# A change to a kernel

A Trainium2 kernel in raw Bass. Each change is traced through the code before it is run; then its result is given, and at the end why.

## The inputs

From the reference program:

~~~python
D_MODEL = 1024
BATCH = 1
SEQ = 256
DEPTH = 4
DEC_BATCH = 8
DEC_SEQ = 8
PAST_LEN = 2048
PAGE_SIZE = 128
N_MIXERS = 3
N_SGU_LAYERS = (DEPTH + 2) // 3
N_RET_LAYERS = (DEPTH + 1) // 3
N_GLA_LAYERS = DEPTH // 3
SGU_CHUNK = 128
SGU_WIDTH = D_MODEL
SGU_GROUPS = 4
RET_HEADS = 4
RET_DK = D_MODEL // RET_HEADS
RET_DV = 2 * D_MODEL // RET_HEADS
RET_CHUNK = 128
ROPE_BASE = 10000.0
GLA_HEADS = 4
GLA_DK = D_MODEL // 2 // GLA_HEADS
GLA_DV = D_MODEL // GLA_HEADS
GLA_GATE_RANK = 16
GLA_TAU = 16.0
GLA_CHUNK = 64
PEER_HEADS = 8
PEER_NKEYS = 128
PEER_EXPERTS = PEER_NKEYS * PEER_NKEYS
PEER_QDIM = 256
PEER_TOPK = 16
PEER_BLOCK = 256
DN_ALPHA = (2.0 * DEPTH) ** 0.25
DN_BETA = (8.0 * DEPTH) ** -0.25
LN_EPS = 1e-5
kernel_name = 'hybrid_sgu_retnet_gla_peer_step'
F32 = jnp.float32
~~~

The reference program's inputs, by name, type and shape:

~~~text
x_prompt: float32 [1, 256, 1024]
x_sample: float32 [8, 8, 1024]
state_ret: float32 [1, 8, 4, 256, 512]
state_gla: float32 [1, 8, 4, 128, 256]
sgu_w_in: float32 [2, 1024, 2048]
sgu_b_in: float32 [2, 2048]
sgu_v_g: float32 [2, 1024]
sgu_v_b: float32 [2, 1024]
sgu_w_s: float32 [2, 4, 128, 128]
sgu_b_s: float32 [2, 4, 128]
sgu_w_out: float32 [2, 1024, 1024]
ret_w_in: float32 [1, 1024, 6144]
ret_gn_g: float32 [1, 2048]
ret_w_out: float32 [1, 2048, 1024]
gla_w_in: float32 [1, 1024, 3088]
gla_w_a2: float32 [1, 16, 512]
gla_b_a: float32 [1, 512]
gla_rms_g: float32 [1, 256]
gla_w_out: float32 [1, 1024, 1024]
peer_w_q: float32 [4, 1024, 2048]
peer_keys_a: float32 [4, 128, 128]
peer_keys_b: float32 [4, 128, 128]
peer_u: float32 [4, 16384, 1024]
peer_v: float32 [4, 16384, 1024]
ln_g: float32 [4, 2, 1024]
ln_b: float32 [4, 2, 1024]
~~~

## The kernel

This version passes the check below. Parts that the changes do not touch are left out, as marked.

~~~python
from collections import namedtuple
import math
from contextlib import ExitStack, contextmanager
import numpy as np
import concourse.bass as bass
from concourse import mybir
F32 = mybir.dt.float32
F16 = mybir.dt.float16
U32 = mybir.dt.uint32
ALU = mybir.AluOpType
ACT = mybir.ActivationFunctionType
AX = mybir.AxisListType.X
D = 1024
KT = D // 128
PROMPT, NB, LS = 256, 8, 8
SAMPLE = NB * LS
T = PROMPT + SAMPLE
ROWS = [128, 128, SAMPLE]
TILES = [(0, 128), (128, 128), (256, SAMPLE)]
DEPTH = 4
PAST = 2048
H = 4
EPS = 1e-5
ALPHA = (2.0 * DEPTH) ** 0.25
# ... lines 25 to 39 stand in the diff
Job = namedtuple("Job", "col kind dest func bias scale width")
Side = namedtuple("Side", "signals load mask biases scalar vector tensor store")
Norm = namedtuple("Norm", "centre scaled squares deviation high sums offset")
# ... lines 43 to 45 left out
def shape_constants():
# ... lines 47 to 68 left out
    for i, (t0, n) in enumerate(TILES):
# ... lines 70 to 78 left out
    rows = np.ones((128, 1), f)
    return {
# ... lines 81 to 89 left out
        "c_levels": np.ascontiguousarray(np.stack(levels).astype(f).transpose(1, 0, 2)),
        "c_start": (rows * start[None]).astype(f),
        "c_dec": (rows[:, None] * dec[None]).astype(f),
# ... lines 93 to 98 stand in the diff
    def phase(*names):
        handles = [nc.alloc_semaphore(f"{n}_{nc.next_id()}") for n in names]
        with nc.Block() as block:
# ... lines 102 to 104 left out
    def linker(eng, sem):
        n = [0]
        def link(ins):
            n[0] += 1
            ins.then_inc(sem, 1)
            eng.wait_ge(sem, n[0])
        return link
    root = ExitStack()
    def sb(name, shape, dt=F32, ctx=root):
        return ctx.enter_context(nc.sbuf_tensor(f"{name}_{nc.next_id()}", shape, dt))
    ps = root.enter_context(nc.psum_tensor("ps", [128, 8, 512], F32))
    x_T = sb("x_T", [128, KT, T])
# ... lines 117 to 119 left out
    ident = sb("ident", [128, 128])
    mean_w = sb("mean_w", [128, 128])
    ln_T = sb("ln_T", [128, 2, DEPTH, 2, KT])
    ones = sb("ones", [1, 128])
    w_ones = sb("w_ones", [1, 128])
    eps = sb("eps", [128, 1])
# ... lines 126 to 131 stand in the diff
        pieces = [(i, t0, r, q) for i, (t0, r) in enumerate(TILES) for q in range(KT // 4)]
        def turned(n, r):
            return ps[:, n % 2, :].rearrange("p (j t) -> p j t", j=4)[:, :, 0:r]
        @block.sync
        def _(sp):
            sp.dma_start(ident[:], io["c_ident"]).then_inc(s.loaded, 16)
            sp.dma_start(x_tok[:, 0:2, :], io["x_prompt"].rearrange("b (i p) d -> p (b i) d", p=128)
                         ).then_inc(s.loaded, 16)
            sp.dma_start(x_tok[0:SAMPLE, 2, :], io["x_sample"].rearrange("b l d -> (b l) d")
                         ).then_inc(s.loaded, 16)
            sp.dma_start(ones[:], io["c_ones"]).then_inc(s.ln, 16)
# ... lines 143 to 146 left out
        def _(dve):
# ... lines 148 to 152 left out
            for n, (i, t0, r, q) in enumerate(pieces):
                dve.wait_ge(s.hi, n + 1)
                at = (slice(None), slice(4 * q, 4 * q + 4), slice(t0, t0 + r))
                nc.vector.tensor_tensor(x_lo[at], turned(n, r), x_hi[at], ALU.subtract).then_inc(s.tp_used, 1)
        @block.tensor
        def _(pe):
            pe.wait_ge(s.loaded, 48)
            for n, (i, t0, r, q) in enumerate(pieces):
                if n >= 2:
                    pe.wait_ge(s.tp_used, n - 1)
# ... lines 163 to 168 left out
            nc.tensor.transpose(ps[:, 2, 0:128], ln_rows[:], ident[:]).then_inc(s.tp, 1)
        @block.scalar
        def _(act):
            for n, (i, t0, r, q) in enumerate(pieces):
                at = (slice(None), slice(4 * q, 4 * q + 4), slice(t0, t0 + r))
                act.wait_ge(s.tp, n + 1)
                nc.scalar.copy(x_T[at], turned(n, r))
                nc.scalar.copy(x_hi[at], turned(n, r)).then_inc(s.hi, 1)
            act.wait_ge(s.tp, len(pieces) + 1)
            nc.scalar.copy(ln_T[:].rearrange("p m l w k -> p (m l w k)"), ps[:, 2, 0:128])
    def norm(layer, which, y_scale, sq, sd):
        def gain(k):
# ... lines 181 to 183 left out
        def centre(dve, s):
            for e in range(2):
# ... lines 186 to 190 left out
                nc.vector.scalar_tensor_tensor(out=x_T[:, f, PROMPT:T], in0=x_T[:, f, PROMPT:T],
                                               scalar=ALPHA * y_scale,
                                               in1=ps[:, 4, 256 * e:256 * e + 256].rearrange("p (b t) -> p b t", b=4),
                                               op0=ALU.mult, op1=ALU.add).then_inc(s.n_sum, 1)
            dve.wait_ge(s.n_mean, 1)
            for m in range(KT // 2):
                two = x_T[:, 2 * m:2 * m + 2, :]
                mean = ps[:, 5, 0:T].rearrange("p (o t) -> p o t", o=1).to_broadcast([128, 2, T])
                nc.vector.tensor_tensor(two, two, mean, ALU.subtract).then_inc(s.n_cen, 1)
# ... lines 200 to 221 left out
        def high(act, s, dst=x_hi):
            for k in range(KT):
                act.wait_ge(s.n_w, k + 1)
                nc.scalar.activation(dst[:, k, :], x_T[:, k, :], ACT.Identity, bias=shift(k)).then_inc(s.n_hi, 1)
# ... lines 226 to 236 left out
        def offset(pool, s):
            pool.wait_ge(s.n_lo, KT)
            nc.gpsimd.tensor_tensor(x_T[:], x_T[:], ln_T[:, 1, layer, which, :].rearrange("p (k o) -> p k o", o=1)
                                    .to_broadcast([128, KT, T]), ALU.add).then_inc(s.n_x, 1)
# ... lines 241 to 243 left out
    def project_in(w, jobs, layer, side=None, spaced=False):
# ... lines 245 to 252 left out
        with ExitStack() as ctx, phase(*arrivals, "w_hi", "w_lo", "lo_pool", "scaled", "pad", "out", "out_used",
                                       *NORM_SIGNALS, *(side.signals if side else ())) as (block, s):
            nm = None
            if layer:
                sq = sb("sq", [128, KT, T], ctx=ctx)
                sd = sb("sd", [128, T], ctx=ctx)
                nm = norm_of_experts(layer - 1, sq, sd)
# ... lines 260 to 263 left out
            w_hi = sb("w_hi", [128, 2, KT, GROUP], F16, ctx=ctx)
            w_lo = sb("w_lo", [128, 2, KT, GROUP], F16, ctx=ctx)
# ... lines 266 to 289 left out
            def _(pool):
                if nm:
                    for m in range(2, PARTS):
                        at = (slice(None), 0, tiles_of(m), slice(0, jobs[0].width))
# ... lines 294 to 416 left out
    def job(col, kind, dest, func=None, bias=None, scale=1.0, width=GROUP):
# ... lines 418 to 423 left out
            w_hi = sb("w_hi", [128, 4, D], F16, ctx=ctx)
            w_lo = sb("w_lo", [128, 4, D], F16, ctx=ctx)
# ... lines 426 to 584 left out
    def recurrent(kd, width, chunks, att, qc, qm, kp, km, dec, v, gate_T, gain, centre, s_in, state_in, state_out_p,
# ... lines 586 to 596 left out
        at = {u: n for n, u in enumerate(units)}
        et = width // 128
        with ExitStack() as ctx, phase(*(f"in{m}" for m in range(S0)), *(f"o{m}" for m in range(S1)), "first", "p_out", "kv",
# ... lines 600 to 714 left out
            def _(dve):
# ... lines 716 to 740 left out
                def moments(h):
# ... lines 742 to 750 left out
                    else:
                        link(nc.vector.tensor_tensor(ms[:, h, :], mv[:, h, :, 0], mv[:, h, :, 0], ALU.mult))
                        ins = nc.vector.tensor_tensor(ms[:, h, :], ms[:, h, :], mv[:, h, :, 1], ALU.add)
                    ins.then_inc(s.var, 1)
                def factors(h):
                    dve.wait_ge(s.std, h + 1)
                    ins = nc.vector.reciprocal(rs[:, h, :], sd[:, h, :])
                    if centre:
                        link(ins)
                        ins = nc.vector.scalar_tensor_tensor(out=off[:, h, :], in0=mv[:, h, :, 0], scalar=-1.0,
# ... lines 761 to 891 left out
                gain = sb("gain", [128, 16], ctx=ctx)
# ... lines 893 to 978 left out
    def gla(j, layer):
        with ExitStack() as cg:
# ... lines 981 to 983 left out
            with ExitStack() as ctx:
# ... lines 985 to 992 left out
                gain = sb("gain", [128, 8], ctx=ctx)
                with ExitStack() as cq:
# ... lines 995 to 1005 left out
                    with phase("loaded", "step", "z", "z_sb", "az", "ez", "l1", "cum", "dif", "mag", "ex", "lev", "sc",
# ... lines 1007 to 1036 left out
                        def _(pe):
# ... lines 1038 to 1042 left out
                            for n, (lv, i) in enumerate(units):
                                t0, r = TILES[i]
# ... lines 1045 to 1065 left out
                        def _(act):
# ... lines 1067 to 1076 left out
                            for lv in range(1, LEVELS):
# ... lines 1078 to 1083 left out
                                nc.scalar.activation(ex[:, p], dif[:, p], ACT.Exp, scale=-1.0 / 16).then_inc(s.ex, 1)
# ... lines 1085 to 1087 left out
                            nc.scalar.activation(ex[:, p], dif[:, p], ACT.Exp, scale=-1.0 / 16).then_inc(s.ex, 1)
                            act.wait_ge(s.ex, LEVELS - 1)
                            nc.scalar.activation(dif[:, 1 - p], cum[:], ACT.Exp, scale=1.0 / 16).then_inc(s.ex, 1)
# ... lines 1091 to 1102 left out
                        def _(dve):
                            link = linker(dve, s.step)
# ... lines 1105 to 1116 left out
                            def spread(lv):
                                size = 2 ** lv
                                a = cum[:].rearrange("p h (n c) -> p (h n) c", c=size)
                                o = dif[:, lv % 2].rearrange("p h (n c) -> p (h n) c", c=size)
                                mid = a[:, :, size // 2 - 1:size // 2].to_broadcast([128, H * T // size, size])
                                nc.vector.tensor_tensor(o, a, mid, ALU.subtract).then_inc(s.dif, 1)
                            def spread_last():
# ... lines 1124 to 1129 left out
                                for h in range(H):
                                    a = cum[:, h, PROMPT:T].rearrange("p (n c) -> p n c", c=LS)
                                    ins = nc.vector.tensor_tensor(o[:, h, PROMPT:T].rearrange("p (n c) -> p n c", c=LS),
# ... lines 1133 to 1135 left out
                            def gather(lv):
                                for n, (l2, i) in enumerate(units):
                                    if l2 != lv:
                                        continue
                                    t0, r = TILES[i]
# ... lines 1141 to 1189 left out
                recurrent(1, 256, [(0, 0, 64), (0, 64, 128), (1, 0, 64), (1, 64, 128)], att, qc,
                          qm[:].rearrange("p h k g j r -> p h k g (j r)"), kp, km, dec, v, g_T, gain, False, s_in,
                          io["state_gla"][j], out[4][j], out[5][j], io["gla_w_out"][j], w_slots)
            project_out(io["gla_w_out"][j], g_T, 8, layer, w_slots)
# ... lines 1194 to 1252 stand in the diff
                if len(shape) == 1:
                    return flat
                return flat.rearrange(f"p ({' '.join(names)}) -> p {' '.join(names)}",
                                      **dict(zip(names[1:], shape[1:])))
            def words(*shape):
                n = math.prod(shape)
                taken[0] += n
                return folded(behind[:, taken[0] - n:taken[0]], shape)
# ... lines 1261 to 1267 left out
            cand = words(2, PK, PK)
            cand2 = words(2, PK, PK)
            hot_ij = halves(4, PK, PK)
            pick = words(9, PH, PK)
            keys = words(2, NK)
            keys_no = words(NK)
# ... lines 1274 to 1276 left out
            best = words(2, PK)
            ci = words(2, PK).bitcast(U32)
            ij = words(4, PK).bitcast(U32)
# ... lines 1280 to 1286 stand in the diff
            def heads_of(i):
                return slice(0, per_row(i) * PH // 2)
            def lo_ready(eng, n):
                if by_pool(n):
                    eng.wait_ge(s.lo_pool, pool_count[n] + 1)
                else:
# ... lines 1293 to 1310 stand in the diff
                    if kind == "q":
                        src = query_block(layer, c)
                    elif kind == "u":
                        src = io["peer_uT"][layer * NK + c]
                    else:
                        src = io["peer_v"][layer * NK + c].rearrange("e (k d) -> e k d", d=128)
                    sp.dma_start(raw[:, n % RING], src).then_inc(raw_sem[n % RING], 16)
# ... lines 1318 to 1324 stand in the diff
            def _(act):
                def high(n):
                    p = n % RING
                    if n >= RING:
                        act.wait_ge(raw_sem[p], 16 * (n // RING))
                    if by_pool(n):
                        nc.scalar.activation(raw[:, p], raw[:, p], ACT.Copy, scale=scale_of(n)).then_inc(s.scaled, 1)
                        act.wait_ge(s.scaled, pool_count[n] + 1)
                    if n >= RING:
                        act.wait_ge(s.blk, n - RING + 1)
                    if by_pool(n):
                        nc.scalar.copy(b_hi[:, p], raw[:, p]).then_inc(s.hi, 1)
# ... lines 1337 to 1362 stand in the diff
                        act.wait_ge(s.sc, m + 1)
                        n = 2 * per_row(i)
                        nc.scalar.copy(sc[:, m, 0:n],
                                       ps[:, score_bank(m), 0:NK * n].rearrange("p (e n) -> p e n", e=n)
                                       ).then_inc(s.sc_sb, 1)
                def exponentials():
                    for i in range(3):
                        gate = pick[:, 3 * i + 2, heads_of(i)]
                        act.wait_ge(s.shift, 3 * (PH // 2 - 1) + i + 1)
# ... lines 1372 to 1383 stand in the diff
                nm.squares(act, s)
                high(2)
                nm.deviation(act, s)
                nm.high(act, s)
                for n in range(total):
                    kind = order[n][0]
                    if kind == "q":
                        query(n)
                    if n == first_u + EXP_AT:
# ... lines 1393 to 1407 stand in the diff
                        p = n % RING
                        pool.wait_ge(s.hi, n + 1)
                        nc.gpsimd.tensor_tensor(b_lo[:, p], raw[:, p], b_hi[:, p], ALU.subtract
                                                ).then_inc(s.lo_pool, 1)
            @block.tensor
            def _(pe):
                def feature_block(n, bank):
                    p = n % RING
                    dst = ps[:, bank, 0:T]
                    pe.wait_ge(s.hi, n + 1)
                    for k in range(KT):
                        if n == 0:
                            pe.wait_ge(s.n_lo, k + 1)
                        nc.tensor.matmul(dst, b_hi[:, p, k, :], x_hi[:, k, :], start=(k == 0), stop=False)
                        nc.tensor.matmul(dst, b_hi[:, p, k, :], x_lo[:, k, :], start=False, stop=False)
                    lo_ready(pe, n)
                    for k in range(KT):
                        last = nc.tensor.matmul(dst, b_lo[:, p, k, :], x_hi[:, k, :], start=False,
# ... lines 1426 to 1450 stand in the diff
                        if m >= 6:
                            pe.wait_ge(s.sc_sb, m - 5)
                        for e in range(4):
                            row, col = (0, NK * e) if i < 2 else (SAMPLE * (e // 2), NK * (e % 2))
                            last = nc.tensor.matmul(ps[row:row + r, score_bank(m), col:col + NK],
                                                    q_T[:, 4 * g + e, t0:t0 + r], keys[:, e % 2, :], start=True,
# ... lines 1457 to 1486 stand in the diff
                    kind, c = order[n]
                    if kind == "q":
                        if n >= 2:
# ... lines 1490 to 1509 stand in the diff
                def low(n):
                    p = n % RING
                    dve.wait_ge(s.hi, n + 1)
                    nc.vector.scalar_tensor_tensor(out=b_lo[:, p].rearrange("p k e -> p (k e)"),
# ... lines 1514 to 1523 stand in the diff
                        last = nc.vector.max(out=v_of(jj)[:, 0:8], in_=src(jj))
                    link(last)
                    for jj in range(n):
# ... lines 1527 to 1538 left out
                def choose(g, i):
# ... lines 1540 to 1560 left out
                    ids = idf[:, 0:2 * nh].rearrange("p (h n) k -> p h n k", n=2)
                    for n in range(2):
                        rows = [128, nh * PK, PK]
# ... lines 1564 to 1573 left out
                    for n in range(2):
                        nc.vector.tensor_reduce(pick[:, 3 * i + n, heads], hot_ij[:, 2 * n:2 * n + nh], AX, ALU.add)
# ... lines 1576 to 1610 stand in the diff
                    for i in range(3):
# ... lines 1612 to 1631 stand in the diff
            yield_layers[layer % 3](layer // 3, layer)
            peer(layer)
        with ExitStack() as ctx, phase(*NORM_SIGNALS, "tp", "out0", "out1", "stored") as (block, s):
# ... lines 1635 to 1637 left out
            nm = norm_of_experts(DEPTH - 1, sq, sd)
# ... lines 1639 to 1649 left out
            def _(act):
# ... lines 1651 to 1653 left out
                for i in range(3):
                    act.wait_ge(s.tp, 1 + i)
                    nc.scalar.copy(*half_of(i, 0)).then_inc(s.out0, 1)
# ... lines 1657 to 1667 left out
            def _(sp):
                for i in range(3):
                    sp.wait_ge(s.out0, i + 1)
                    sp.wait_ge(s.out1, i + 1)
                    dst = out[0][0, 128 * i:128 * i + 128, :] if i < 2 else out[1].rearrange("b l d -> (b l) d")
                    sp.dma_start(dst, y_tok[0:ROWS[i], i, :]).then_inc(s.stored, 16)
# ... lines 1674 to 1678 left out
def kernel(**inputs):
# ... lines 1680 to 1695 left out
    io = {n[3:]: nc.dram_tensor(n, v.shape, mybir.dt.from_np(v.dtype), kind="ExternalInput").ap()
# ... lines 1697 to 1701 left out
~~~

## The check

Each version is built for the chip and then run in the instruction-level simulator with its race detector on. The run must end, and the outputs must be finite and agree with the reference within bounds. A version can fail by a data race, a semaphore race, a deadlock, NaN or inf, wrong values, a read of memory that it has not written, or a refusal by the build. The simulator fills memory that was never written with NaN and refuses most reads of bytes that still belong to an earlier tile.

## Change 1, to the kernel above

~~~diff
--- before.py
+++ after.py
@@ -25,15 +25,17 @@
 GROUP = 512
 LEVELS = 7
 PH, PK, NK = 8, 16, 128
-HALF = NK // 2
 RING = 3
-REUSE = 4
 ORDER = (2, 0, 1)
 GT = 8
-GROUPS = T // GT
-CHOOSE_AT = 72
+GROUPS = PROMPT // GT
+CHOOSE_AT = 67
 POOL_TO = 72
 EXP_AT, TURN_AT, LISTS_AT = 50, 51, 53
+GATES_AT = 56
+PICKS = PH * PK * SAMPLE // 128
+CHUNK = 16
+BUFS = 6
 U_SCALE, V_SCALE, G_SCALE = 64.0, 16.0, 16.0
 W_SCALE = 64.0
 LOWEST = -3.0e38
@@ -93,6 +95,8 @@
         "c_ident": np.eye(128, dtype=f),
         "c_iota": (rows * np.arange(NK)[None]).astype(f),
         "c_ones": np.ones((1, 128), f),
+        "c_tok": (np.arange(128) % SAMPLE).astype(f)[:, None],
+        "c_pair": (V_SCALE * (np.arange(128)[:, None] % SAMPLE == np.arange(SAMPLE)[None, :])).astype(f),
     }
 def build(nc, io, out):
     @contextmanager
@@ -126,6 +130,7 @@
     warm = sb("warm", [128, 1])
     y_eps = sb("y_eps", [128, 2])
     x_spill = nc.dram_tensor("x_spill", [128, KT, T], F32, kind="Internal").ap()
+    h_dram = nc.dram_tensor("h_dram", [128, NK, SAMPLE], F32, kind="Internal").ap()
     with ExitStack() as start_ctx, phase("loaded", "ln", "tp", "tp_used", "hi") as (block, s):
         x_tok = sb("x_tok", [128, 3, D], ctx=start_ctx)
         ln_rows = sb("ln_rows", [128, 128], ctx=start_ctx)
@@ -1194,59 +1199,72 @@
     def query_block(layer, n):
         return io["peer_w_q"][layer][:, NK * n:NK * n + NK].rearrange("(k p) n -> p k n", p=128)
     def peer(layer):
-        order = [("q", n) for n in range(2 * PH)]
-        order += [("u", c) for c in range(HALF)] + [("u", c) for c in range(HALF + REUSE, NK)]
-        for k in range(REUSE):
-            order += [("v", HALF - REUSE + k), ("u", HALF + k)]
-        order += [("v", c) for c in range(HALF - REUSE)] + [("v", c) for c in range(HALF, NK)]
+        order = [("q", n) for n in range(2 * PH)] + [("u", c) for c in range(NK)] + [("v", c) for c in range(NK)]
         total = len(order)
-        first_u, last_u = 2 * PH, order.index(("u", HALF + REUSE - 1))
-        u_order = [c for kind, c in order if kind == "u"]
-        v_order = [c for kind, c in order if kind == "v"]
-        def slot(c):
-            return c if c < HALF else c - REUSE
+        first_u, first_v = 2 * PH, 2 * PH + NK
         def by_pool(n):
-            return n < POOL_TO
+            if n < POOL_TO:
+                return True
+            return (n - POOL_TO) % 2 == 0 if n < first_v else (n - first_v) % 4 == 3
         pool_count = [sum(by_pool(m) for m in range(n)) for n in range(total + 1)]
-        start_1, start_2 = first_u + HALF, last_u + 1
-        after = {}
-        for j in range(GROUPS):
-            after.setdefault(start_1 + j * 56 // GROUPS, []).append(j)
-            after.setdefault(start_2 + j * 56 // GROUPS, []).append(GROUPS + j)
-        G_BANKS = ((7, 0, 1), (7, 5, 6))
-        SCORE_BANKS = (0, 1, 2, 3, 4, 7)
-        H_BANK = 5
+        after = {first_u + GATES_AT + 2 * j: j for j in range(GROUPS)}
+        made = [GATES_AT + 2 * j + 1 for j in range(GROUPS)]
+        first_gated = made[0]
+        G_BANKS = (0, 2, 6)
+        SCORE_BANKS = (0, 1, 2, 3, 6, 7)
+        H_BANK = 4
         score_after = {4 * g + 5: g for g in range(PH // 2)}
-        slots = NK - REUSE
+        elem_at = {first_v + 5 + q: q for q in range(PICKS)}
+        add_at = {first_v + 16 + q * 27 // 16: q for q in range(PICKS)}
+        row_at = {n + 1: q + BUFS for n, q in add_at.items() if q + BUFS < PICKS}
+        def gated(c):
+            return GT * sum(m <= c for m in made)
         def score_bank(m):
             return SCORE_BANKS[m % 6]
-        def group_bank(j):
-            return G_BANKS[j // GROUPS][j % 3]
+        def group(j):
+            return ps[:, G_BANKS[j % 3]:G_BANKS[j % 3] + 2, :].rearrange("p b (t a) -> p (b t) a", a=NK)
         with ExitStack() as ctx, phase("raw0", "raw1", "raw2", "scaled", "hi", "lo_pool", "lo_vec", "blk", "q_used",
                                        "gelu", "loaded", "sc", "sc_sb", "step", "shift", "exp", "ready", "tp", "tp_used",
                                        "gates", "low", "eq", "hot", "grp", "mult", "w_hi", "w_lo", "spill",
+                                       "rest", "gated", "ids", "acc", "gain", "h_out0", "h_out1",
+                                       *(f"el{m}" for m in range(PICKS // 8)), *(f"row{m}" for m in range(BUFS)),
                                        *NORM_SIGNALS) as (block, s):
-            acts = sb("acts", [128, slots, T], ctx=ctx)
+            acts = sb("acts", [128, NK, PROMPT], ctx=ctx)
             b_hi = sb("b_hi", [128, RING, KT, 128], F16, ctx=ctx)
             b_lo = sb("b_lo", [128, RING, KT, 128], F16, ctx=ctx)
-            w_hi = sb("w_hi", [128, RING, T], F16, ctx=ctx)
-            w_lo = sb("w_lo", [128, RING, T], F16, ctx=ctx)
+            w_hi = sb("w_hi", [128, RING, PROMPT], F16, ctx=ctx)
+            w_lo = sb("w_lo", [128, RING, PROMPT], F16, ctx=ctx)
             iota = sb("iota", [128, NK, 2], F16, ctx=ctx)
-            lists_T = sb("lists_T", [128, 3, T], F16, ctx=ctx)
+            lists_T = sb("lists_T", [128, 3, PROMPT], F16, ctx=ctx)
+            fresh = sb("fresh", [128, RING, PROMPT], ctx=ctx)
+            stage = sb("stage", [128, 2, CHUNK, SAMPLE], ctx=ctx)
+            own = sb("own", [128, 2, D], ctx=ctx)
+            acc = sb("acc", [128, D], ctx=ctx)
+            ids_row = sb("ids_row", [128, PICKS], U32, ctx=ctx)
+            ids_el = sb("ids_el", [128, PICKS], U32, ctx=ctx)
+            gate_s = sb("gate_s", [128, PICKS], ctx=ctx)
+            h_s = sb("h_s", [128, PICKS], ctx=ctx)
+            pair = sb("pair", [128, SAMPLE], ctx=ctx)
+            tok = sb("tok", [128, 1], ctx=ctx)
             raw_sem = (s.raw0, s.raw1, s.raw2)
-            nm = norm(layer, 0, W_SCALE, acts[:, HALF:HALF + KT, :], acts[:, HALF - 1, :])
-            spare = x_T[:].rearrange("p k t -> p (k t)").bitcast(F16)
-            used = [0]
-            def half_words(n):
-                used[0] += n
-                return spare[:, used[0] - n:used[0]]
-            ea_T = half_words(T)
+            h_out = (s.h_out0, s.h_out1)
+            el_sem = (s.el0, s.el1, s.el2, s.el3, s.el4, s.el5, s.el6, s.el7)
+            row_sem = (s.row0, s.row1, s.row2, s.row3, s.row4, s.row5)
+            flat = acts[:].rearrange("p a t -> p (a t)")
+            nm = norm(layer, 0, W_SCALE, flat[:, 0:KT * T].rearrange("p (k t) -> p k t", k=KT),
+                      flat[:, KT * T:(KT + 1) * T])
+            x_flat = x_T[:].rearrange("p k t -> p (k t)")
+            spare, own_half = x_flat.bitcast(F16), own[:].rearrange("p b d -> p (b d)").bitcast(F16)
+            ea_T = spare[:, 0:PROMPT]
             eb_T, gh_T, gl_T = (lists_T[:, m, :] for m in range(3))
-            hot_b = half_words(2 * GT * NK).rearrange("p (g t k e) -> p g t k e", g=2, t=GT // 2, e=2)
-            hot = half_words(GT * HALF).rearrange("p (t k e) -> p t k e", t=GT // 2, e=2)
-            hot_hi = half_words(2 * GT * HALF).rearrange("p (g t k e) -> p g t k e", g=2, t=GT // 2, e=2)
-            hot_lo = half_words(2 * GT * HALF).rearrange("p (g t k e) -> p g t k e", g=2, t=GT // 2, e=2)
-            behind = acts[:, CHOOSE_AT:slots, :].rearrange("p a t -> p (a t)")
+            def one_hots(flat_half, n):
+                return flat_half.rearrange("p (g t k e) -> p g t k e", g=n, t=GT // 2, e=2)
+            hot_b = one_hots(spare[:, PROMPT:PROMPT + 2 * GT * NK], 2)
+            hot = one_hots(spare[:, PROMPT + 2 * GT * NK:PROMPT + 3 * GT * NK], 1)[:, 0]
+            hot_hi, hot_lo = (one_hots(own_half[:, 2 * GT * NK * m:2 * GT * NK * (m + 1)], 2) for m in range(2))
+            rows = [own[:, 0, :], own[:, 1, :], x_flat[:, 0:D], x_flat[:, D:2 * D]]
+            rows += [stage[:, m].rearrange("p c t -> p (c t)") for m in range(2)]
+            behind = acts[:, CHOOSE_AT:NK, :].rearrange("p a t -> p (a t)")
             taken = [0]
             def folded(flat, shape):
                 names = "abc"[:len(shape)]
@@ -1280,7 +1298,7 @@
             ijf = halves(4, PK)
             tot = words(3, PH)
             inv = words(3, PH)
-            gt_T = words(T)
+            gt_T = words(PROMPT)
             dsts = (ea_T, eb_T, gt_T)
             def per_row(i):
                 return 2 if i < 2 else 1
@@ -1293,18 +1311,18 @@
                     eng.wait_ge(s.lo_vec, n - pool_count[n] + 1)
             def scale_of(n):
                 return V_SCALE if order[n][0] == "v" else U_SCALE
-            def spread(x, width, t):
-                return x[:, t].rearrange("p (t o e) -> p t o e", o=1, e=2).to_broadcast([128, GT // 2, width, 2])
-            def numbers(k0, width):
-                return iota[:, k0:k0 + width].rearrange("p (o k) e -> p o k e", o=1).to_broadcast(
-                    [128, GT // 2, width, 2])
+            def spread(x, t):
+                return x[:, t].rearrange("p (t o e) -> p t o e", o=1, e=2).to_broadcast([128, GT // 2, NK, 2])
+            def numbers():
+                return iota[:].rearrange("p (o k) e -> p o k e", o=1).to_broadcast([128, GT // 2, NK, 2])
             def tokens(j):
-                return slice(GT * (j % GROUPS), GT * (j % GROUPS) + GT)
+                return slice(GT * j, GT * j + GT)
             @block.sync
             def _(sp):
                 for m, name in enumerate(("peer_keys_aT", "peer_keys_bT")):
                     sp.dma_start(keys[:, m, :], io[name][layer]).then_inc(s.loaded, 16)
-                sp.dma_start(keys_no, io["c_iota"]).then_inc(s.loaded, 16)
+                for dst, name in ((keys_no, "c_iota"), (tok[:], "c_tok"), (pair[:], "c_pair")):
+                    sp.dma_start(dst, io[name]).then_inc(s.loaded, 16)
                 for n in range(RING, total):
                     kind, c = order[n]
                     lo_ready(sp, n - RING)
@@ -1318,7 +1336,8 @@
                     if n == 2 * PH:
                         sp.wait_ge(s.n_x, 1)
                         sp.dma_start(x_spill, x_T[:]).then_inc(s.spill, 16)
-                sp.wait_ge(s.mult, 2 * GROUPS)
+                sp.wait_ge(s.mult, GROUPS)
+                sp.wait_ge(s.acc, PICKS)
                 sp.dma_start(x_T[:], x_spill).then_inc(s.spill, 16)
                 sp.wait_ge(s.spill, 32)
             @block.scalar
@@ -1337,26 +1356,43 @@
                     else:
                         nc.scalar.activation(b_hi[:, p], raw[:, p], ACT.Copy, scale=scale_of(n)).then_inc(s.hi, 1)
                     if order[n][0] == "v":
-                        gated_high(v_order.index(order[n][1]))
-                def gated_high(k):
-                    c = v_order[k]
-                    act.wait_ge(s.mult, GROUPS if c < HALF else 2 * GROUPS)
-                    nc.scalar.copy(w_hi[:, k % RING], acts[:, slot(c), :]).then_inc(s.w_hi, 1)
+                        gated_high(order[n][1])
+                def gated_high(c):
+                    act.wait_ge(s.mult, GROUPS)
+                    if c >= first_gated:
+                        act.wait_ge(s.gated, c - first_gated + 1)
+                    nc.scalar.copy(w_hi[:, c % RING], acts[:, c, :]).then_inc(s.w_hi, 1)
                 def query(n):
                     act.wait_ge(s.blk, n + 1)
                     nc.scalar.activation(q_T[:, n, :], ps[:, H_BANK + n % 2, 0:T], ACT.Copy,
                                          scale=1.0 / U_SCALE).then_inc(s.q_used, 1)
                 def gelu(n):
                     c = order[n][1]
-                    k = u_order.index(c)
+                    bank, part = H_BANK + c % 2, gated(c)
                     act.wait_ge(s.blk, n + 1)
-                    if slot(c) >= CHOOSE_AT:
+                    if c >= CHOOSE_AT:
                         act.wait_ge(s.low, 1)
-                    if c in range(HALF, HALF + REUSE):
-                        act.wait_ge(s.w_hi, c - HALF + 1)
-                        act.wait_ge(s.w_lo, c - HALF + 1)
-                    nc.scalar.activation(acts[:, slot(c), :], ps[:, H_BANK + k % 2, 0:T], ACT.Gelu_apprx_tanh,
+                    if c >= first_gated + RING:
+                        act.wait_ge(s.gated, c - RING - first_gated + 1)
+                    if part:
+                        nc.scalar.activation(fresh[:, c % RING, 0:part], ps[:, bank, 0:part], ACT.Gelu_apprx_tanh,
+                                             scale=1.0 / U_SCALE)
+                    if part < PROMPT:
+                        nc.scalar.activation(acts[:, c, part:PROMPT], ps[:, bank, part:PROMPT], ACT.Gelu_apprx_tanh,
+                                             scale=1.0 / U_SCALE)
+                    m = c // CHUNK
+                    if m >= 2:
+                        act.wait_ge(h_out[m % 2], 16 * (m // 2))
+                    nc.scalar.activation(stage[:, m % 2, c % CHUNK, :], ps[:, bank, PROMPT:T], ACT.Gelu_apprx_tanh,
                                          scale=1.0 / U_SCALE).then_inc(s.gelu, 1)
+                def store_h(m):
+                    act.wait_ge(s.gelu, CHUNK * (m + 1))
+                    nc.scalar.dma_start(h_dram[:, CHUNK * m:CHUNK * m + CHUNK, :], stage[:, m % 2]
+                                        ).then_inc(h_out[m % 2], 16)
+                def rest(j):
+                    act.wait_ge(s.grp, j + 1)
+                    nc.scalar.copy(acts[:, made[j]:NK, tokens(j)],
+                                   group(j)[:, :, made[j]:NK].rearrange("p t a -> p a t")).then_inc(s.rest, 1)
                 def scores(g):
                     for i in range(3):
                         m = 3 * g + i
@@ -1372,12 +1408,12 @@
                         nc.scalar.activation(gate, gate, ACT.Exp).then_inc(s.exp, 1)
                 def lists():
                     act.wait_ge(s.spill, 16)
-                    for i, (t0, r) in enumerate(TILES):
+                    for i, (t0, r) in enumerate(TILES[:2]):
                         act.wait_ge(s.tp, i + 1)
                         for m in range(3):
                             nc.scalar.copy(dsts[m][:, t0:t0 + r], ps[:, i, 128 * m:128 * m + r]
                                            ).then_inc(s.tp_used, 1)
-                    act.wait_ge(s.tp_used, 9)
+                    act.wait_ge(s.tp_used, 6)
                     nc.scalar.copy(gh_T, gt_T).then_inc(s.gates, 1)
                 high(0)
                 high(1)
@@ -1393,15 +1429,46 @@
                         exponentials()
                     if n == first_u + LISTS_AT:
                         lists()
+                    if n - 1 in after:
+                        rest(after[n - 1])
                     if kind == "u":
                         gelu(n)
+                    if first_u < n <= first_v and (n - first_u) % CHUNK == 0:
+                        store_h((n - first_u) // CHUNK - 1)
                     if n in score_after:
                         scores(score_after[n])
                     if n + RING < total:
                         high(n + RING)
             @block.gpsimd
             def _(pool):
+                values = io["peer_v"].rearrange("c e d -> (c e) d")
+                h_flat = h_dram.rearrange("e c (t o) -> (e c t) o", o=1)
+                def row(q):
+                    pool.wait_ge(s.ids, 1)
+                    nc.gpsimd.indirect_dma_start(
+                        out=rows[q % BUFS], out_offset=None, in_=values,
+                        in_offset=bass.IndirectOffsetOnAxis(ap=ids_row[:, q:q + 1], axis=0)
+                    ).then_inc(row_sem[q % BUFS], 16)
+                def element(q):
+                    nc.gpsimd.indirect_dma_start(
+                        out=h_s[:, q:q + 1], out_offset=None, in_=h_flat,
+                        in_offset=bass.IndirectOffsetOnAxis(ap=ids_el[:, q:q + 1], axis=0)
+                    ).then_inc(el_sem[q // 8], 16)
                 for n in range(total):
+                    if n == first_v - 2:
+                        pool.wait_ge(s.grp, GROUPS)
+                        for q in range(4):
+                            row(q)
+                    if n == first_v + 5:
+                        pool.wait_ge(s.h_out0, 16 * (NK // CHUNK // 2))
+                        pool.wait_ge(s.h_out1, 16 * (NK // CHUNK // 2))
+                        for q in range(4, BUFS):
+                            row(q)
+                    if n in elem_at:
+                        element(elem_at[n])
+                    if n in row_at:
+                        pool.wait_ge(s.acc, row_at[n] - BUFS + 1)
+                        row(row_at[n])
                     if n == RING:
                         nm.offset(pool, s)
                     if by_pool(n):
@@ -1426,25 +1493,26 @@
                                                 stop=(k == KT - 1))
                     last.then_inc(s.blk, 1)
                 def v_block(n):
-                    p, k = n % RING, v_order.index(order[n][1])
-                    begin, end = k == 0, k == NK - 1
+                    p, c = n % RING, order[n][1]
+                    begin, end = c == 0, c == NK - 1
                     pe.wait_ge(s.hi, n + 1)
                     lo_ready(pe, n)
-                    pe.wait_ge(s.w_hi, k + 1)
-                    pe.wait_ge(s.w_lo, k + 1)
+                    pe.wait_ge(s.w_hi, c + 1)
+                    pe.wait_ge(s.w_lo, c + 1)
                     for f in range(KT):
                         for m, (vv, ww) in enumerate(((b_hi, w_hi), (b_hi, w_lo), (b_lo, w_hi))):
-                            lhs, g = vv[:, p, f, :], k % RING
-                            nc.tensor.matmul(ps[:, f // 2, 256 * (f % 2):256 * (f % 2) + 256], lhs, ww[:, g, 0:PROMPT],
-                                             start=(begin and m == 0 and f % 2 == 0), stop=(end and m == 2),
-                                             skip_group_check=True)
-                            last = nc.tensor.matmul(ps[:, 4, SAMPLE * f:SAMPLE * f + SAMPLE], lhs, ww[:, g, PROMPT:T],
-                                                    start=(begin and m == 0 and f == 0), stop=(end and m == 2),
-                                                    skip_group_check=True)
+                            last = nc.tensor.matmul(ps[:, f // 2, 256 * (f % 2):256 * (f % 2) + 256], vv[:, p, f, :],
+                                                    ww[:, c % RING, :], start=(begin and m == 0 and f % 2 == 0),
+                                                    stop=(end and m == 2), skip_group_check=True)
                     last.then_inc(s.blk, 1)
+                def sample_rows():
+                    pe.wait_ge(s.acc, PICKS)
+                    for f in range(KT):
+                        nc.tensor.matmul(ps[:, 4, SAMPLE * f:SAMPLE * f + SAMPLE], acc[:, 128 * f:128 * f + 128],
+                                         pair[:], start=True, stop=True)
                 def scores(g):
                     if g == 0:
-                        pe.wait_ge(s.loaded, 48)
+                        pe.wait_ge(s.loaded, 80)
                     pe.wait_ge(s.q_used, 4 * g + 4)
                     for i, (t0, r) in enumerate(TILES):
                         m = 3 * g + i
@@ -1457,30 +1525,22 @@
                                                     stop=True)
                         last.then_inc(s.sc, 1)
                 def turn():
-                    for i, (t0, r) in enumerate(TILES):
+                    for i, (t0, r) in enumerate(TILES[:2]):
                         pe.wait_ge(s.ready, i + 1)
                         for m in range(3):
                             src = pick[:, 3 * i + m, heads_of(i)].rearrange("p h k -> p (h k)")
-                            if i < 2:
-                                last = nc.tensor.transpose(ps[:, i, 128 * m:128 * m + r], src, ident[:])
-                                continue
-                            for o in (0, SAMPLE):
-                                at = slice(o, o + SAMPLE)
-                                last = nc.tensor.matmul(ps[at, i, 128 * m:128 * m + SAMPLE], src[at], ident[at, at],
-                                                        start=True, stop=True)
+                            last = nc.tensor.transpose(ps[:, i, 128 * m:128 * m + r], src, ident[:])
                         last.then_inc(s.tp, 1)
                 def scatter(j):
-                    p, h = j % 2, j // GROUPS
+                    p = j % 2
                     pe.wait_ge(s.hot, j + 1)
                     if j >= 3:
                         pe.wait_ge(s.mult, j - 2)
-                    if j == GROUPS:
-                        pe.wait_ge(s.gelu, NK)
+                        pe.wait_ge(s.rest, j - 2)
                     for e in range(GT):
-                        dst = ps[:, group_bank(j), HALF * e:HALF * e + HALF]
-                        rows = hot_b[:, p, e // 2, :, e % 2]
-                        nc.tensor.matmul(dst, rows, hot_hi[:, p, e // 2, :, e % 2], start=True, stop=False)
-                        last = nc.tensor.matmul(dst, rows, hot_lo[:, p, e // 2, :, e % 2], start=False, stop=True)
+                        dst, row = group(j)[:, e, :], hot_b[:, p, e // 2, :, e % 2]
+                        nc.tensor.matmul(dst, row, hot_hi[:, p, e // 2, :, e % 2], start=True, stop=False)
+                        last = nc.tensor.matmul(dst, row, hot_lo[:, p, e // 2, :, e % 2], start=False, stop=True)
                     last.then_inc(s.grp, 1)
                 nm.sums(pe, s)
                 for n in range(total):
@@ -1490,20 +1550,20 @@
                             pe.wait_ge(s.q_used, n - 1)
                         feature_block(n, H_BANK + n % 2)
                     elif kind == "u":
-                        k = u_order.index(c)
-                        if k < 2:
-                            pe.wait_ge(s.q_used, 2 * PH - 1 + k)
+                        if c < 2:
+                            pe.wait_ge(s.q_used, 2 * PH - 1 + c)
                         else:
-                            pe.wait_ge(s.gelu, k - 1)
-                        feature_block(n, H_BANK + k % 2)
+                            pe.wait_ge(s.gelu, c - 1)
+                        feature_block(n, H_BANK + c % 2)
                     else:
                         v_block(n)
                     if n in score_after:
                         scores(score_after[n])
                     if n == first_u + TURN_AT:
                         turn()
-                    for j in after.get(n, ()):
-                        scatter(j)
+                    if n in after:
+                        scatter(after[n])
+                sample_rows()
             @block.vector
             def _(dve):
                 link = linker(dve, s.step)
@@ -1514,10 +1574,9 @@
                                                    in0=raw[:, p].rearrange("p k e -> p (k e)"), scalar=scale_of(n),
                                                    in1=b_hi[:, p].rearrange("p k e -> p (k e)"), op0=ALU.mult,
                                                    op1=ALU.subtract).then_inc(s.lo_vec, 1)
-                def gated_low(k):
-                    c = v_order[k]
-                    dve.wait_ge(s.w_hi, k + 1)
-                    nc.vector.tensor_tensor(w_lo[:, k % RING], acts[:, slot(c), :], w_hi[:, k % RING], ALU.subtract
+                def gated_low(c):
+                    dve.wait_ge(s.w_hi, c + 1)
+                    nc.vector.tensor_tensor(w_lo[:, c % RING], acts[:, c, :], w_hi[:, c % RING], ALU.subtract
                                             ).then_inc(s.w_lo, 1)
                 def top16(n, src, scratch, v_of, i_of):
                     for jj in range(n):
@@ -1576,35 +1635,61 @@
                 def finish(i):
                     at = heads_of(i)
                     gate = pick[:, 3 * i + 2, at]
+                    dst = gate if i < 2 else gate_s[:].rearrange("p (h k) -> p h k", k=PK)
                     dve.wait_ge(s.exp, i + 1)
                     link(nc.vector.tensor_reduce(tot[:, i, at], gate, AX, ALU.add))
                     link(nc.vector.reciprocal(inv[:, i, at], tot[:, i, at]))
-                    nc.vector.scalar_tensor_tensor(out=gate, in0=gate, scalar=G_SCALE,
+                    nc.vector.scalar_tensor_tensor(out=dst, in0=gate, scalar=G_SCALE,
                                                    in1=inv[:, i, at].rearrange("p (h o) -> p h o", o=1)
                                                    .to_broadcast([128, at.stop, PK]), op0=ALU.mult, op1=ALU.mult
                                                    ).then_inc(s.ready, 1)
+                def sample_ids():
+                    ia, ib = (pick[:, 6 + m, heads_of(2)].rearrange("p h k -> p (h k)") for m in range(2))
+                    at_row, at_el = (cand[:, m].rearrange("p a b -> p (a b)")[:, 0:PICKS] for m in range(2))
+                    nc.vector.scalar_tensor_tensor(out=at_row, in0=ia, scalar=float(NK), in1=ib, op0=ALU.mult,
+                                                   op1=ALU.add)
+                    link(nc.vector.scalar_tensor_tensor(out=at_el, in0=ib, scalar=float(NK), in1=ia, op0=ALU.mult,
+                                                        op1=ALU.add))
+                    nc.vector.tensor_scalar(at_row, at_row, float(layer * NK * NK), None, ALU.add)
+                    link(nc.vector.tensor_scalar(at_el, at_el, float(SAMPLE), tok[:], ALU.mult, ALU.add))
+                    nc.vector.tensor_copy(ids_row[:], at_row)
+                    nc.vector.tensor_copy(ids_el[:], at_el).then_inc(s.ids, 1)
                 def hots(j):
                     t, p = tokens(j), j % 2
                     if j:
                         dve.wait_ge(s.hot, j)
-                    nc.vector.tensor_tensor(hot[:], numbers(HALF * (j // GROUPS), HALF), spread(ea_T, HALF, t),
-                                            ALU.is_equal).then_inc(s.eq, 1)
-                    nc.vector.tensor_tensor(hot_b[:, p], numbers(0, NK), spread(eb_T, NK, t), ALU.is_equal)
+                    nc.vector.tensor_tensor(hot, numbers(), spread(ea_T, t), ALU.is_equal).then_inc(s.eq, 1)
+                    nc.vector.tensor_tensor(hot_b[:, p], numbers(), spread(eb_T, t), ALU.is_equal)
                     dve.wait_ge(s.eq, j + 1)
-                    nc.vector.tensor_tensor(hot_hi[:, p], hot[:], spread(gh_T, HALF, t), ALU.mult)
-                    nc.vector.tensor_tensor(hot_lo[:, p], hot[:], spread(gl_T, HALF, t), ALU.mult
-                                            ).then_inc(s.hot, 1)
+                    nc.vector.tensor_tensor(hot_hi[:, p], hot, spread(gh_T, t), ALU.mult)
+                    nc.vector.tensor_tensor(hot_lo[:, p], hot, spread(gl_T, t), ALU.mult).then_inc(s.hot, 1)
                 def multiply(j):
-                    half, lo = j // GROUPS, (j // GROUPS) * (HALF - REUSE)
-                    if j % GROUPS == 0:
-                        dve.wait_ge(s.gelu, NK if half else HALF)
+                    dve.wait_ge(s.gelu, made[j])
                     dve.wait_ge(s.grp, j + 1)
-                    at = acts[:, lo:lo + HALF, tokens(j)] if not half else acts[:, HALF - REUSE:slots, tokens(j)]
-                    nc.vector.tensor_tensor(at, at, ps[:, group_bank(j), :].rearrange("p (t a) -> p a t", a=HALF),
-                                            ALU.mult).then_inc(s.mult, 1)
+                    at = acts[:, 0:made[j], tokens(j)]
+                    nc.vector.tensor_tensor(at, at, group(j)[:, :, 0:made[j]].rearrange("p t a -> p a t"), ALU.mult
+                                            ).then_inc(s.mult, 1)
+                def gate_fresh(c):
+                    dve.wait_ge(s.gelu, c + 1)
+                    at = acts[:, c, 0:gated(c)]
+                    nc.vector.tensor_tensor(at, at, fresh[:, c % RING, 0:gated(c)], ALU.mult).then_inc(s.gated, 1)
+                def add_row(q):
+                    if q % 8 == 0:
+                        dve.wait_ge(el_sem[q // 8], 128)
+                        nc.vector.tensor_tensor(h_s[:, q:q + 8], h_s[:, q:q + 8], gate_s[:, q:q + 8], ALU.mult
+                                                ).then_inc(s.gain, 1)
+                        dve.wait_ge(s.gain, q // 8 + 1)
+                    dve.wait_ge(row_sem[q % BUFS], 16 * (q // BUFS + 1))
+                    weight = h_s[:, q:q + 1]
+                    if q == 0:
+                        nc.vector.tensor_scalar(acc[:], rows[0], weight, None, ALU.mult).then_inc(s.acc, 1)
+                        return
+                    dve.wait_ge(s.acc, q)
+                    nc.vector.scalar_tensor_tensor(out=acc[:], in0=rows[q % BUFS], scalar=weight, in1=acc[:],
+                                                   op0=ALU.mult, op1=ALU.add).then_inc(s.acc, 1)
                 nm.centre(dve, s)
                 nm.scaled(dve, s)
-                dve.wait_ge(s.loaded, 48)
+                dve.wait_ge(s.loaded, 80)
                 link(nc.vector.tensor_copy(iota[:], keys_no.rearrange("p (k o) -> p k o", o=1)
                                            .to_broadcast([128, NK, 2])))
                 for g in range(PH // 2):
@@ -1612,20 +1697,25 @@
                         choose(g, i)
                 for i in range(3):
                     finish(i)
+                sample_ids()
                 dve.wait_ge(s.gates, 1)
                 nc.vector.tensor_tensor(gl_T, gt_T, gh_T, ALU.subtract).then_inc(s.low, 1)
                 dve.wait_ge(s.low, 1)
                 hots(0)
                 for n in range(total):
-                    for j in after.get(n - RING, ()):
-                        if j + 1 < 2 * GROUPS:
-                            hots(j + 1)
+                    done = n - RING
+                    if after.get(done, GROUPS) + 1 < GROUPS:
+                        hots(after[done] + 1)
                     if n >= RING and not by_pool(n):
                         low(n)
-                    if n >= RING and order[n][0] == "v":
-                        gated_low(v_order.index(order[n][1]))
-                    for j in after.get(n - RING, ()):
-                        multiply(j)
+                    if order[n][0] == "v":
+                        gated_low(order[n][1])
+                    if done in after:
+                        multiply(after[done])
+                    if first_gated <= done - first_u < NK:
+                        gate_fresh(done - first_u)
+                    if n in add_at:
+                        add_row(add_at[n])
     with root:
         yield_layers = (sgu, retention, gla)
         for layer in range(DEPTH):
~~~

### Trace

1. The diff, in order.
 - Constants: `HALF` and `REUSE` go; `GROUPS` = 256/8 = 32, `CHOOSE_AT` 67, `PICKS` = 8·16·64/128 = 64, `BUFS` 6. Inputs `c_tok`, `c_pair` and DRAM `h_dram` are added.
 - Order: 16 q, 128 u, 128 v blocks. Groups take two banks from 0, 2, 6; features use banks 4 and 5.
 - Buffers: `acts` narrows to 256 tokens; `fresh`, `stage`, `own`, `acc`, ids and picks are new. Aliases over `x_T`, `own`, `stage` and `behind` move.
 - SP: five constants loaded; the `x_T` reload also waits on `acc`.
 - ACT: split gelu, `store_h`, `rest`.
 - Pool: indirect row and element DMAs.
 - PE: v blocks cover the prompt only, `sample_rows` writes bank 4, scatter is wider.
 - DVE: `sample_ids`, `gate_fresh`, `add_row`, changed `multiply`.

2. Space. Old `acts` is 124·320·4 = 158720 bytes; new is 128·256·4 = 131072, saving 27648. The w and list buffers save 768 + 384. Additions are fresh 3072, stage 8192, own 8192, acc 4096, ids 512, gates and h 512, pair 256, tok 4: 24836. The net is 3964 bytes smaller. `behind` falls from 52·320 = 16640 words to 61·256 = 15616; part of its carving is left out, so that total cannot be formed.

3. Aliases. `ea_T`, `hot_b` and `hot` take 256 + 2048 + 1024 halves, 1664 words of `x_T`. They are written after `act.wait_ge(s.spill, 16)` and, on DVE, after `gates`. `hot_hi` and `hot_lo` fill exactly the 4096 halves of `own`. Could rows overwrite live one-hots? Pool waits `s.grp` at 32 before rows 0 to 3, after every scatter read. Rows 4 and 5 reuse `stage` after both `h_out` reach 64, hence after all eight stores. Norm scratch takes flat words 0 to 2879, below word 67·256; gelu 0 follows the blocks that waited on all `n_lo`.

4. Gating split. `made` = 57, 59, ..., 119. At c = 56 `part` is 0 and all goes to `acts`. At c = 57 `part` is 8: `rest(0)` has put gates in acts[57:128, 0:8], gelu writes tokens 8:256 there and 0:8 to `fresh`. At c = 119 and after, `part` is 256 and the second activation is skipped. `multiply(j)` covers columns below `made[j]`; `gate_fresh(c)` covers tokens below `gated(c)`. Each (c, token) is multiplied once. `rest` precedes `gelu` on ACT, whose queue is strict FIFO, so the gelu count awaited by `gate_fresh` covers it. `fresh` slot c % 3 is rewritten after `gated` reaches c-3-57+1.

5. Could `rest(0)` destroy choose scratch above column 67? It waits `grp` 1, which needs `hot` 1, issued after `dve.wait_ge(s.low, 1)`. The last read, of `gt_T`, is that low subtraction; `pick` was turned before `gates`, and `sample_ids` precedes it on DVE. Closed.

6. PSUM. Groups occupy 0-1, 2-3, 6-7, and 8·128 words fill two banks. Scatter 3 waits `mult` 1 and `rest` 1 before rewriting 0-1. Scatter 0 follows `gates`, after the turn copies of banks 0 and 1. V block 0 waits `w_hi` 1, behind `mult` 32 and every `rest` in ACT order. Query 14 uses bank 4 and u 0 waits `q_used` 15; u 1 waits 16.

7. Do ACT and DVE read one group together? `rest(0)` waits `grp` 1 after gelu 56; `multiply(0)` waits `gelu` 57 and `grp` 1. Nothing orders them, and both read banks 0-1. In the Trainium skill's PSUM page two engines reading one bank × quadrant at once collide on hardware, reads included. No bytes are written by either there, so ordinary race rules see no conflict; a check by bank could object. This stays open.

8. One-hot reuse. `hots(j+1)` rewrites parity of j-1 after `multiply(j-1)`, which waited `grp` j, so `scatter(j-1)` is complete. `hot` itself is protected by `dve.wait_ge(s.hot, j)` and `eq`.

9. Sample indices. Partition p holds token p % 64, with four heads by 16 picks per half, hence 64 columns. Row index is layer·16384 + 128·ia + ib, matching chunk ia and row ib of `peer_v`. Element index is (128·ib + ia)·64 + tok, matching `[e, c, t]`. All are below 2^24, so fp32 is exact. The second instruction of each pair is linked, covering the first by queue order; `ids` follows both copies.

10. DMA counts. `stage` chunk 2 waits `h_out0` at 16; chunk 7 is stored at n = first_v. Each `el` semaphore takes eight DMAs and is read only at the full 128. Row 6 follows `acc` 1 and the DVE wait on row semaphore 0 at 16, so two fills never share it in flight. The last add is q = 63 at first_v + 16 + 106 = first_v + 122, inside the loop. Its row, 63, is issued by `row_at` after add 57. `loaded` is 80 for five DMAs.

11. Deadlock. PE scatter j follows u block 56+2j and needs `hots(j)`, at DVE iteration 57+2j. DVE before it needs `hi` at most for block 55+2j, issued by ACT three iterations earlier. ACT `rest(j)` is one iteration after that scatter. At n = first_u + c, `gate_fresh(c-3)` is available to gelu c. In the v phase `gated_low` at n needs `w_hi` from ACT iteration n-3, and add 0 at first_v + 16 needs element 7 at first_v + 12. Pool's `acc` wait for row 6 follows add 0 by one iteration. No cycle appears.

12. Operands and scale. GpSimd touches no PSUM; indirect DMA is on its queue as required. `pair` maps 128 partitions to 64 tokens with 16, and `gate_s` carries 16, the same 256 as the prompt path. `sample_rows` writes bank 4 at 64·f, the layout `centre` reads. Each `start=True` clears bits, not earlier slices' data, and nothing accumulates afterwards. The reload into `x_T` waits for `acc` 64, after rows 2 and 3 are read.

13. Weighing. The riskiest new SBUF access is `rest` into future columns, closed by `grp`, `hot` and `low`. The paired PSUM reads of step 7 remain the main risk, with the unseen carving of `behind` second. No unordered write, bad index or cycle was found, so the forecast is a pass, with a bank conflict as the leading alternative.

Verdict before the run: it passes the check (chance of passing: 68 in 100).

### Result

The version failed with a data race.

~~~text
PsumBankConflict: PSUM bank conflict (core 0): DVE READ(ps) and the earlier Activation READ(ps) both use PSUM bank 0, partitions 0-31, and nothing orders them: the earlier instruction is Activation instruction #382 and engine DVE is only synchronized with Activation instructions through #381.
Prior Instruction I-2745 : ACT TensorCopy wait:S[grp_1464]>=1 out=[dt.float32@acts_1502_set+14592:[[32768, 128], [256, 71], [1, 8]]] in=[dt.float32@ps_set+57:[[4096, 128], [1, 71], [128, 8]]]  update:S[rest_1469]++1
Current Instruction I-14024 : DVE TensorTensor wait:S[grp_1464]>=1 out=[dt.float32@acts_1502_set:[[32768, 128], [256, 57], [1, 8]]] in=[dt.float32@acts_1502_set:[[32768, 128], [256, 57], [1, 8]], dt.float32@ps_set:[[4096, 128], [1, 57], [128, 8]]] op=AluOpType.mult  update:S[mult_1465]++1
~~~

## Trying a fix

Step 7 found this: ACT I-2745 is `rest(0)` reading columns 57 up, DVE I-14024 is `multiply(0)` reading columns 0 to 56, both released by `grp_1464` at 1, in bank 0. A repair must order each pair; DVE can wait on the existing `rest` count.

~~~diff
--- before.py
+++ after.py
@@ -1666,4 +1666,5 @@
                 def multiply(j):
                     dve.wait_ge(s.gelu, made[j])
+                    dve.wait_ge(s.rest, j + 1)
                     dve.wait_ge(s.grp, j + 1)
                     at = acts[:, 0:made[j], tokens(j)]
~~~

`multiply(j)` now follows `rest(j)` for all 32 groups; `rest(j+3)` already follows `mult` j+1 through scatter j+3. ACT reaches `rest(j)` at u block 57+2j, needing `gated` only through block 53+2j, while DVE waits at 59+2j, so no cycle appears. No buffer grows. The remaining risk is a fault hidden later: the indirect DMAs, the aliases or the left-out carving of `behind`. A pass is likelier than not. Chance of passing: 77 in 100.

The patched version passed the check.

The pass confirms that nothing unordered remains between the two readers. The patched version was not run on a chip. The added wait cures the fault and gives up only the overlap of the two reads of one group. `rest` already waits for `grp` j + 1, so `multiply`'s own `grp` wait is now redundant. Making `rest` wait for `mult` j + 1 instead looks free of a cycle, but was not run.

## Why change 1 failed

The Trainium skill's PSUM page decides it: two engines may not access one bank × quadrant at once, reads against reads and disjoint columns included. Before the change only DVE's `multiply` read a scattered group, and PE waited for `mult` before reusing its bank for a later group. On a chip the page reports status 1004 and mostly wrong data in colliding readers. This kernel's collision on a chip is not run.

The trace in hindsight. The forecast of a pass was wrong. Step 7 found the exact pair and wrote "Nothing orders them, and both read banks 0-1", then let "ordinary race rules see no conflict" keep it open, and step 13 ranked it below a pass. The skill page, which step 7 itself cited, counts reads against reads.

The printed waits settle it before the run: `rest` increments `s.rest`, yet `multiply` waits only `gelu` and `grp`, and only PE waits on `s.rest`. Step 7's remark that no bytes are written is true and irrelevant, because the rule concerns the bank.

Step 6 checked PE's writes against both readers but not the two readers against each other. Recounting step 2's 24836 and 3964 bytes, step 4's `made` values and step 10's last add at first_v + 122 finds no error.

To carry over. When a change splits the evacuation of one PSUM group between ScalarE and VectorE, check that, in each bank × quadrant that both read, one engine's read is ordered after the other's completed read. A shared wait on the producing matmul does not order the two readers, even at disjoint columns.
